# Two-layer backbone: attention and state-space mixers with gated convolutional feed-forward blocks

A Trainium2 kernel in Tile, and a series of changes to it. Each change is traced through the code, then its result is given.

The kernel keeps four 128-row residual tiles `X` in SBUF and runs attention, a feed-forward block, a state-space block and a second feed-forward block over them. Weights arrive by DMA as `wr` tiles, `wsplit` divides each into a float32r high and low part on ScalarE and VectorE, and `mm3` multiplies with three TensorE products into PSUM banks. `down` makes an output projection in two column halves; its second pass runs one token group `lead` steps behind the other, with weights in four `wh`/`wl` slots plus any `spare` pairs. `Dots` computes the first feed-forward block's gates and the modulation vectors of later blocks by kept VectorE reductions, interleaved with the first feed-forward block, and `Filler` generators feed TensorE between phases. Semaphores and slots are derived from tile accesses, while `keep` holds chosen instructions in program order.

## The inputs

The reference program's inputs, by name, type and shape:

~~~text
x: float32 [1, 256, 1024]
c: float32 [1, 1024]
ctx: float32 [1, 256, 1024]
c_ctx: float32 [1024]
ada_w: float32 [2, 1024, 6144]
ada_b: float32 [2, 6144]
norm_w: float32 [2, 4, 1024]
attn_w_in: float32 [1, 1024, 1536]
pool_w: float32 [1, 4, 64, 64]
pool_scale: float32 [1, 256]
q_gain: float32 [1, 128]
k_gain: float32 [1, 128]
attn_w_out: float32 [1, 1024, 1024]
ssm_w_in: float32 [1, 1024, 5184]
ssm_conv_w: float32 [1, 3072, 4]
ssm_conv_b: float32 [1, 3072]
ssm_A_log: float32 [1, 2, 32]
ssm_dt_bias: float32 [1, 2, 32]
ssm_D: float32 [1, 32]
ssm_norm_w: float32 [1, 2048]
ssm_w_out: float32 [1, 2048, 1024]
ffn_w_up: float32 [2, 1024, 5632]
ffn_conv_w: float32 [2, 5632, 3]
ffn_conv_b: float32 [2, 5632]
ffn_w_down: float32 [2, 2816, 1024]
~~~

## The kernel

This version passes the check below. Parts that the changes do not touch are left out, as marked.

~~~python
from contextlib import ExitStack
import numpy as np
import concourse.bass as bass
import concourse.tile as tile
from concourse import mybir
from concourse._compat import with_exitstack
F32 = mybir.dt.float32
F32R = mybir.dt.float32r
AF = mybir.ActivationFunctionType
ALU = mybir.AluOpType
AX = mybir.AxisListType
PSUM = bass.MemoryType.PSUM
DRAM = bass.MemoryType.DRAM
P = 128
D = 1024
KD = 8
SEQ = 256
EPS = 1e-6
HD = 128
FF = 2816
KF = 22
LAT = (0, 1)
CTX = (2, 3)
class Lay:
    def __init__(self):
        self.at = {}
        self.n = 0
    def add(self, name, cols):
        self.at[name] = (self.n, cols)
        self.n += cols
def _layout(items):
    lay = Lay()
    for n, c in items:
        lay.add(n, c)
    return lay
L_ID = _layout([("ident", 128), ("cond", 16), ("nw00", 8), ("nw02", 8), ("nw10", 8), ("nw12", 8)])
L_AT = _layout([("cos", 256), ("sin", 256), ("qg", 128), ("qgs", 128), ("kg", 128), ("kgs", 128),
                ("psc", 2), ("poolw", 256)])
L_FF = _layout([("cw0", 132), ("cb0", 44), ("cw1", 132), ("cb1", 44)])
L_SS = _layout([("tri", 640), ("cw", 96), ("cb", 24), ("D", 16), ("nw", 16), ("dtb", 64), ("alog", 64)])
def host_arrays(inp):
# ... lines 42 to 44 left out
    def fm(v):
        return v.reshape(-1, P).T
    def bc(v):
        return np.broadcast_to(v.reshape(1, -1), (P, v.size))
    def up(w):
        n = w.shape[1] // P
        return np.ascontiguousarray(w.reshape(KD, P, n, P).transpose(2, 1, 0, 3).reshape(n, P, D))
    def mv(w):
        nk, nh = w.shape[0] // P, w.shape[1] // 512
        return np.ascontiguousarray(w.reshape(nk // 2, 2, P, nh, 512).transpose(3, 0, 2, 1, 4).reshape(nh, nk // 2, P, D))
# ... lines 55 to 97 left out
    col = np.tile(np.arange(64, dtype=f), rows)
# ... lines 99 to 124 left out
def tile_backbone(ctx: ExitStack, tc: tile.TileContext, ins, out, dbg=None):
    nc = tc.nc
    V, A, G, T = nc.vector, nc.scalar, nc.gpsimd, nc.tensor
    def in_order(*engines):
        return tc.manual_schedule(engines={e.engine for e in engines})
    keep = tc.keep_in_program_order
    dbg = dbg or {}
    cp = ctx.enter_context(tc.tile_pool(name="cp", bufs=1))
    wp = ctx.enter_context(tc.tile_pool(name="wp", bufs=4))
    hp = ctx.enter_context(tc.tile_pool(name="hp", bufs=1))
    rp = ctx.enter_context(tc.tile_pool(name="rp", bufs=5))
    tp = ctx.enter_context(tc.tile_pool(name="tp", bufs=14))
    sp = ctx.enter_context(tc.tile_pool(name="sp", bufs=4))
    pp = ctx.enter_context(tc.tile_pool(name="pp", bufs=5, space=PSUM))
    pa = ctx.enter_context(tc.tile_pool(name="pa", bufs=2, space=PSUM))
    dp = ctx.enter_context(tc.tile_pool(name="dp", bufs=2, space=DRAM))
    def bank():
        return pp.tile([P, 512], F32, tag="b", name="bank")
    def bank_c():
        return pa.tile([P, 512], F32, tag="c", bufs=1, name="bankc")
    def bank_a():
        return pa.tile([P, 512], F32, tag="a", bufs=2, name="banka")
    class Filler:
        def __init__(self):
            self.q = []
        def add(self, gen):
            self.q.append(gen)
        def step(self, us):
            while us > 0 and self.q:
                try:
                    us -= next(self.q[0])
                except StopIteration:
                    self.q.pop(0)
        def drain(self):
            self.step(1e9)
    fl = Filler()
    def big(shape, dt, name):
        return rp.tile(shape, dt, tag="r16", name=name)
    def tmp(shape, dt=F32, name="tmp"):
        return tp.tile(shape, dt, tag="t2", name=name)
    def tmq(shape, dt=F32):
        return tp.tile(shape, dt, tag="t1", bufs=6, name="tmq")
    pid = cp.tile([P, L_ID.n], F32, tag="pid", name="pid")
    nc.sync.dma_start(out=pid, in_=ins["pid"])
    def pidv(n):
        o, c = L_ID.at[n]
        return pid[:, o:o + c]
    ident = pidv("ident")
    X = []
    for t in range(4):
        X.append(cp.tile([P, D], F32, tag=f"x{t}", name=f"x{t}"))
    def load_x(t):
        nc.sync.dma_start(out=X[t], in_=ins["x" if t < 2 else "ctx"][(t % 2) * P:(t % 2 + 1) * P, :])
    load_x(0)
    load_x(1)
    mh = cp.tile([P, 8], F32, tag="mh", name="mh")
    G.memset(mh, -0.5)
    pff = cp.tile([P, L_FF.n], F32, tag="pff", name="pff")
    def ffv(n):
        o, c = L_FF.at[n]
        return pff[:, o:o + c]
    def wload(src):
        raw = wp.tile([P, D], F32, tag="wr", bufs=4, name="wr")
        nc.sync.dma_start(out=raw, in_=src)
        return raw
    def ada_raw():
        return wp.tile([P, D], F32, tag="wr", bufs=4, name="ar")
    def wsplit(src, dst=None, pin=False):
        raw = wload(src)
        hi = dst[0] if dst else wp.tile([P, D], F32R, tag="wh", bufs=4, name="wh")
        a = A.activation(out=hi, in_=raw, func=AF.Copy)
        if pin:
            keep(a)
        lo = dst[1] if dst else wp.tile([P, D], F32R, tag="wl", bufs=4, name="wl")
        V.tensor_tensor(out=lo, in0=raw, in1=hi.bitcast(F32), op=ALU.subtract)
        return hi, lo
    def mm3(ps, a, b, start, stop, pin=False):
        m = T.matmul(ps, a[0], b[0], start=start, stop=False)
        if pin:
            keep(m)
        T.matmul(ps, a[0], b[1], start=False, stop=False)
        T.matmul(ps, a[1], b[0], start=False, stop=stop)
    sc = cp.tile([P, KD, 2, 16], F32, tag="sc", name="sc")
    c2 = sp.tile([P, 2, KD], F32, tag="c2", bufs=1, name="c2")
    A.activation(out=c2, in_=pidv("cond").rearrange("p (s k) -> p s k", s=2), func=AF.Silu)
    V.tensor_copy(sc, c2.rearrange("p s k -> p k s").unsqueeze(3).to_broadcast([P, KD, 2, 16]))
    def ada_mm(ps, k, raws, o, n, last):
        for j in range(4):
            T.matmul(ps[32 * j:32 * j + 32, o:o + n], sc[:, k].rearrange("p a b -> p (a b)"), raws[j],
                     start=(k == 0), stop=last, skip_group_check=True, tile_position=(0, 32 * j))
# ... lines 215 to 242 left out
    def ada_sum(u, w):
        ps = bank_c()
        for k in range(0, KD, 2048 // (4 * w)):
# ... lines 246 to 257 left out
            if k + 2048 // (4 * w) == KD:
                bt = tmp([P, w])
                nc.sync.dma_start(out=bt, in_=ins["ada_b"][u, :, 0:w])
            yield 0.95
        sb = tmp([P, w])
# ... lines 263 to 265 left out
        for q in range(w // P):
            T.transpose(pt[:, q, :], sb[:, q * P:(q + 1) * P], ident)
        return sb, pt
    class Dots:
        ORDER = [(0, 0), (0, 1), (0, 2), (0, 3), (1, 0), (1, 1), (1, 2), (0, 4), (0, 5), (0, 6)]
        def __init__(self, pool):
            self.pool, self.gen, self.owed = pool, self.run(), -1.0
            self.cbs = {s: self.cond(s, hp.tile([P, D], F32, tag=f"gw{s}", bufs=1, name="gw")) for s in range(2)}
            self.pda = cp.tile([P, 80], F32, tag="pda", name="pda")
            nc.sync.dma_start(out=self.pda, in_=ins["pda"])
            self.gc = cp.tile([P, P], F32, tag="gc", name="gc")
            G.memset(self.gc, 0.0)
            self.late = []
        def cond(self, s, cb):
            keep(G.dma_start(out=cb, in_=ins["cc"][s].partition_broadcast(P)))
            return cb
        def wt(self):
            return self.pool.tile([P, D], F32, tag="wt", bufs=3, name="wt")
        def run(self):
            for s, p in self.ORDER:
                if p in (0, 4):
                    cb = self.cond(s, self.wt()) if p else self.cbs.pop(s)
                    keep(A.activation(out=cb, in_=cb, func=AF.Silu))
                shift = {1: f"S1a{s}", 4: "S1f0"}.get(p)
                dst = mod_tile(shift) if shift else sp.tile([P, 8], F32, tag="dots", bufs=4, name="dots")
                for k in range(KD):
                    wt = self.wt()
                    keep(G.dma_start(out=wt, in_=ins["ada_wt"][p * KD + k]))
                    keep(V.tensor_tensor_reduce(out=wt, in0=wt, in1=cb, scale=1.0, scalar=self.pda[:, p * KD + k:p * KD + k + 1],
                                                op0=ALU.mult, op1=ALU.add, accum_out=dst[:, k:k + 1]))
                    if k == 3:
                        self.turn()
                    yield
                if p in (2, 5):
                    n, w = (f"G1a{s}", "nw10") if p == 2 else ("G1f0", "nw12")
                    V.scalar_tensor_tensor(out=mod_tile(n), in0=dst, scalar=1.0, in1=pidv(w), op0=ALU.add, op1=ALU.mult)
                elif not shift:
                    i, o, n = {0: (s, 56, f"0f{s}"), 3: (2, 64, "1a0"), 6: (3, 72, "1f0")}[p]
                    V.tensor_tensor(out=self.gc[:, 32 * i:32 * i + 8], in0=dst, in1=self.pda[:, o:o + 8], op=ALU.mult)
                    self.late.append((i, n))
        def turn(self):
            if not self.late:
                return
            pt = bank_c()[:, :P]
            T.transpose(pt, self.gc, ident)
            for i, n in self.late:
                r = slice(32 * i, 32 * i + 8)
                row = tmq([P, P])
                A.activation(out=row[r], in_=pt[r], func=AF.Copy)
                dt = dp.tile([8, P], F32, tag=f"gd{n}", bufs=1, name="gd")
                G.dma_start(out=dt, in_=row[r])
                gws[n] = dt
            self.late = []
        def step(self, n):
            self.owed += n
            while self.owed >= 1.0:
                self.owed -= 1.0
                next(self.gen, None)
        def drain(self):
            for _ in self.gen:
                pass
            self.turn()
    dots = []
    mods = {}
    def mod_tile(n):
        t = cp.tile([P, 8], F32, tag="m" + n, name="m" + n)
        mods[n] = t
        return t
    gws = {}
    def gate_rows(sb, streams, n):
# ... lines 336 to 340 left out
        for s in streams:
            dt = dp.tile([2, 512], F32, tag=f"gd{n}{s}", bufs=1, name="gd")
# ... lines 343 to 346 left out
    def gate_load(n, s, slot):
        w = hp.tile([P, D], F32, tag=f"gw{slot}", bufs=1, name="gw")
        G.dma_start(out=w, in_=gws[f"{n}{s}"].rearrange("a b -> (a b)").partition_broadcast(P))
        gws[f"{n}{s}"] = w
# ... lines 351 to 366 left out
    def rsqrt(ss):
        n = ss.shape[1]
        r = sp.tile([P, n], F32, tag="rs", bufs=8, name="rs")
        G.tensor_tensor(out=r, in0=ss, in1=mh[:, :n], op=ALU.pow)
        return r
    BF16 = mybir.dt.bfloat16
    side = []
    def aside(n=1):
        for _ in range(n):
            if side:
                next(side[0], None)
    def normed(x):
        s2 = sp.tile([P, 2], F32, tag="ss2", bufs=8, name="ss2")
# ... lines 380 to 383 left out
        ss = sp.tile([P, 1], F32, tag="ss", bufs=8, name="ss")
# ... lines 385 to 389 left out
        return xn
    def make_h(tiles, h, gain, shift, base, stage=None, fill=(0.0, 0.0), stops=(), full=None):
        n = len(tiles) * P
        q = 512 // n
        xn = [normed(X[t]) for t in tiles]
        fl.step(fill[0])
        pss = [bank().rearrange("p (k t) -> p k t", k=q) for _ in range(KD // q)]
        for i, x in enumerate(xn):
            for k in range(KD):
                T.transpose(pss[k // q][:, k % q, i * P:(i + 1) * P], x[k // 4][:, (k % 4) * P:(k % 4 + 1) * P], ident)
            if i == 0:
                fl.step(fill[1])
        src = [pss[k // q][:, k % q] for k in range(KD)]
        if stage is not None:
            for kk in range(4):
                A.activation(out=stage[:, 2 * kk:2 * kk + 2, base:base + 256], in_=pss[kk], func=AF.Copy)
            src = [stage[:, k, base:base + 256] for k in range(KD)]
        yield
        for k in range(KD):
            if k in stops:
                yield
            g, sh = mods[gain][:, k:k + 1], mods[shift][:, k:k + 1]
            hi, lo = (a[:, k, base:base + n] for a in h)
            ht = full[k // 4][:, k % 4] if full else tmq([P, n])
            if k % 2 == 0:
                A.activation(out=hi, in_=src[k], func=AF.Identity, scale=g, bias=sh)
                V.tensor_scalar(out=ht, in0=src[k], scalar1=g, scalar2=sh, op0=ALU.mult, op1=ALU.add)
            else:
                A.activation(out=ht, in_=src[k], func=AF.Identity, scale=g, bias=sh)
                A.activation(out=hi, in_=ht, func=AF.Copy)
            V.tensor_tensor(out=lo, in0=ht, in1=hi.bitcast(F32), op=ALU.subtract)
    def run(*gens):
        for gen in gens:
            for _ in gen:
                pass
    def act_tiles(n):
        return big([P, KD, 512], F32R, n + "h"), big([P, KD, 512], F32R, n + "l")
    class Resid:
        def __init__(self, t, gate, pre=None):
            self.t, self.pre, self.gate = t, pre, gate
            self.gw = gws[gate + ("0" if t < 2 else "1")]
            self.s2 = sp.tile([P, 2], F32, tag="rss2", bufs=8, name="rss2")
            self.ys = {}
        def half(self, i, ps):
            y = tmp([P, 512])
            last = len(self.ys) == 1
            A.activation(out=tmq([P, 512], BF16) if last else y, in_=ps, func=AF.Square,
                         scale=self.pre[1] if self.pre else 1.0 / 32.0, accum_out=self.s2[:, i:i + 1])
            gw = self.gw[:, i * 512:(i + 1) * 512]
            if self.pre:
                V.scalar_tensor_tensor(out=y, in0=ps, scalar=self.pre[0], in1=gw, op0=ALU.mult, op1=ALU.mult)
            else:
                V.tensor_tensor(out=y, in0=ps, in1=gw, op=ALU.mult)
            self.ys[i] = y
            if not last:
                return
            ss = sp.tile([P, 1], F32, tag="ss", bufs=8, name="ss")
# ... lines 447 to 449 left out
            x = X[self.t]
            for j, yy in sorted(self.ys.items()):
                xj = x[:, j * 512:(j + 1) * 512]
                V.scalar_tensor_tensor(out=xj, in0=yy, scalar=r, in1=xj, op0=ALU.mult, op1=ALU.add)
            if self.gate in dbg:
                nc.sync.dma_start(out=dbg[self.gate][self.t * P:(self.t + 1) * P, :], in_=x)
    def down(name, act, nk, groups, gate, pre=None, lead=2, room=None, tick=None, end=None, pre_acts=0):
        src = ins[name]
        tiles = [t for g in groups for t in g]
        res = {}
        nkp = nk // 2
        class Acts:
            def __init__(self, g):
                self.c0, self.n, self.a = g[0] * P, len(g) * P, {}
            def __call__(self, k):
                q = 4 if self.n == P else 1
                k0 = k - k % q
                if k0 not in self.a:
                    self.a[k0] = act(k0, min(q, nk - k0), self.c0, self.n)
                return [a[:, k - k0] for a in self.a[k0]]
        def prod(pss, w, k, g, ak, pin=False):
            wk = [a[:, (k % 2) * 512:(k % 2) * 512 + 512] for a in w]
            for i, t in enumerate(g):
                mm3(pss[t], [a[:, i * P:(i + 1) * P] for a in ak], wk, k == 0, k == nk - 1, pin)
        ws = {}
        def ahead(i):
            if i not in ws and i < 2 * nkp:
                ws[i] = wsplit(src[i // nkp, i % nkp], spare.pop(0) if i >= nkp + 4 and spare else None, pin=i >= nkp)
        both = Acts(tiles)
        spare = []
        def first():
            pss = {t: (bank_a if len(tiles) == 2 or t in CTX else bank)() for t in tiles}
            acts = both
            for kp in range(nkp):
                ahead(kp)
                for k in (2 * kp, 2 * kp + 1):
                    ak = acts(k)
                    if k % 2 == 0:
                        ahead(kp + 1)
                    prod(pss, ws[kp], k, tiles, ak)
                    yield 0.65 * len(tiles)
                del ws[kp]
            first.pss = pss
        def second():
            def halves():
                for t in tiles:
                    res[t] = Resid(t, gate, pre(t) if pre else None)
                    res[t].half(0, first.pss[t])
            pss = {t: bank() for t in groups[0]}
            if room:
                spare.extend(room())
            acts = [Acts(g) for g in groups]
            def part(gi, kp):
                g = groups[gi]
                for k in (2 * kp, 2 * kp + 1):
                    prod(pss, ws[nkp + kp], k, g, acts[gi](k), tick is not None)
                    yield 0.65 * len(g)
            def rest():
                for kp in range(nkp - lead, nkp):
                    yield from part(1, kp)
            ahead(nkp)
            for step in range(nkp):
                ahead(nkp + step + 1)
                if tick:
                    tick()
                if step == 1:
                    halves()
                    pss.update({t: bank() for t in groups[1]})
                run(part(0, step))
                if step >= lead:
                    run(part(1, step - lead))
            if end:
                end()
            for k in range(nk - 2 * lead, min(nk, nk - 2 * lead + pre_acts)):
                acts[1](k)
            for t in groups[0]:
                res[t].half(1, pss[t])
            fl.add(rest())
            yield groups[0]
            fl.drain()
            for t in groups[1]:
# ... lines 531 to 534 left out
    def attention():
        with ExitStack() as es:
            ap_ = es.enter_context(tc.tile_pool(name="at", bufs=1))
            pat = ap_.tile([P, L_AT.n], F32, tag="pat", name="pat")
            def pv(n):
                o, c = L_AT.at[n]
                return pat[:, o:o + c]
# ... lines 542 to 565 left out
            for n in ("k", "q"):
                rc = ap_.tile([P, 2, P], F32, tag=n + "rc", name=n + "rc")
                rs = ap_.tile([P, 2, P], F32, tag=n + "rs", name=n + "rs")
# ... lines 569 to 576 left out
            vs = ap_.tile([P, 4, 256], F32, tag="vs", name="vs")
            def heads(ps, t, nh, kind, dst, h0):
# ... lines 579 to 581 left out
                ss = sp.tile([P, 4], F32, tag="ss4", bufs=4, name="ss4")
# ... lines 583 to 601 left out
                else:
                    V.tensor_tensor(out=ro[:, :nh], in0=qn[:, :nh],
                                    in1=pv(kind + "g").unsqueeze(1).to_broadcast([P, nh, P]), op=ALU.mult)
                def turn():
                    pt = bank().rearrange("p (h t) -> p h t", h=4)
                    for i in range(nh):
                        T.transpose(pt[:, i], ro[:, i], ident)
                    o = slice(t * P, (t + 1) * P)
                    A.activation(out=dst[0][:, h0:h0 + nh, o], in_=pt[:, :nh], func=AF.Copy)
                    V.tensor_tensor(out=dst[1][:, h0:h0 + nh, o], in0=pt[:, :nh],
                                    in1=dst[0][:, h0:h0 + nh, o].bitcast(F32), op=ALU.subtract)
                return turn
            def chunk(c):
                ws = ws0 if c == 0 else wnext + [wsplit(ins["w_in"][1, kp]) for kp in range(1, 4)]
                return lambda k, a, b: [w[:, (k % 2) * 512 + a:(k % 2) * 512 + b] for w in ws[k // 2]]
            def col(a, t):
                return [x[:, t * P:(t + 1) * P] for x in a]
# ... lines 619 to 621 left out
            def ada_step(a):
                next(a, None)
# ... lines 624 to 644 left out
            padded, pooled = [], []
            def last_chunk(turn):
                ws2 = [wsplit(ins["w_in"][2, kp]) for kp in range(4)]
                wk = lambda k, a, b: [w[:, (k % 2) * 512 + a:(k % 2) * 512 + b] for w in ws2[k // 2]]
# ... lines 649 to 702 left out
            class Att:
                def __init__(self, t, g):
                    self.t, self.g = t, g
                    self.keys = slice(0, 512) if t < 2 else slice(256, 512)
                    self.nkt = 4 if t < 2 else 2
                def scores(self):
                    t, g, nk = self.t, self.g, self.nkt * P
                    self.pe = []
                    for i in range(3):
# ... lines 712 to 714 left out
                        mx = sp.tile([P, 1], F32, tag="mx", bufs=8, name="mx")
# ... lines 716 to 718 left out
                        sm = sp.tile([P, 1], F32, tag="sm", bufs=8, name="sm")
# ... lines 720 to 722 left out
                        self.pe.append(e)
                def turn(self):
                    self.pts = []
                    for kt in range(self.nkt):
                        pt = bank()
                        for i in range(3):
                            T.transpose(pt[:, i * P:(i + 1) * P], self.pe[i][:, kt * P:(kt + 1) * P], ident)
                        sb = tmp([P, 384])
                        if kt % 2 == 0:
                            V.tensor_copy(sb, pt[:, :384])
                        else:
                            A.activation(out=sb, in_=pt[:, :384], func=AF.Copy)
                        self.pts.append(sb)
# ... lines 736 to 748 left out
            def out_split(half):
                return [wsplit(ins["w_out"][half, kp]) for kp in range(4)]
            def out_prod(half, ws, t, bk):
                ps = bk()
                for n, (k, m, i) in enumerate(order):
# ... lines 754 to 820 left out
    def dump_fm(n, a):
        for i in range(2):
            for k in range(KD):
                nc.sync.dma_start(out=dbg[n][i, k * P:(k + 1) * P, :], in_=a[i][:, k, :].bitcast(F32))
    def dump_x(n, tiles):
        if n in dbg:
            for t in tiles:
                nc.sync.dma_start(out=dbg[n][t * P:(t + 1) * P, :], in_=X[t])
    raws1 = []
    def ffn(l, prev, nt):
        N = nt * P
# ... lines 832 to 834 left out
        cb = ffv(f"cb{l}")
        def prod(ps, w, o, n):
            for k in range(KD):
                mm3(ps[:, o:o + n], [a[:, k * P:(k + 1) * P] for a in w], [a[:, k, o:o + n] for a in h], k == 0, k == KD - 1)
                yield 0.65 * n / 512
        early = [0, KF, 1, KF + 1]
        ews, eps, hs = [], [], []
        def lat_first():
            for m, bk in zip(early, (bank_a, bank_a, bank, bank)):
                ews.append(wsplit(ins[f"w_up{l}"][m]))
                eps.append(bk())
                yield from prod(eps[-1], ews[-1], 0, 256)
        full, rows = [], {}
        def counted(t, gen):
            rows[t] = 0
            for _ in gen:
                rows[t] += 1
                yield
# ... lines 853 to 890 left out
        def conv(ps, m):
            u = tmp([P, 512])
            A.activation(out=u[:, :N], in_=ps[:, :N], func=AF.Identity, scale=cw[:, m, 1:2], bias=cb[:, m:m + 1])
            u3 = u[:, :N].rearrange("p (s t) -> p s t", s=ns)
            p3 = ps[:, :N].rearrange("p (s t) -> p s t", s=ns)
            V.scalar_tensor_tensor(out=u3[:, :, 1:256], in0=p3[:, :, 0:255], scalar=cw[:, m, 0:1],
                                   in1=u3[:, :, 1:256], op0=ALU.mult, op1=ALU.add)
            V.scalar_tensor_tensor(out=u3[:, :, 0:255], in0=p3[:, :, 1:256], scalar=cw[:, m, 2:3],
                                   in1=u3[:, :, 0:255], op0=ALU.mult, op1=ALU.add)
            return u
        def glu(m, val, gate):
            A.activation(out=gate[:, :N], in_=gate[:, :N], func=AF.Silu)
            V.tensor_tensor(out=gT(m), in0=val[:, :N], in1=gate[:, :N], op=ALU.mult)
        us = []
        for i, (m, ps) in enumerate(zip(early, eps)):
            if ns == 2:
                run(prod(ps, ews[i], 256, 256))
            us.append(conv(ps, m))
        glu(0, us[0], us[1])
        glu(1, us[2], us[3])
        first = 2
        if ns == 2:
            es = ExitStack()
            dots.append(Dots(es.enter_context(tc.tile_pool(name="ar", bufs=3))))
        def gsplit(k, m, c0, n):
            g = gts[k // per][:, k % per:k % per + m, c0:c0 + n]
            mk = tmp if m * n > 256 else tmq
            hi, lo = tmp([P, m, n], F32R), mk([P, m, n], F32R)
            A.activation(out=hi, in_=g, func=AF.Copy)
            V.tensor_tensor(out=lo, in0=g, in1=hi.bitcast(F32), op=ALU.subtract)
            return hi, lo
        def room():
            xw = [big([P, 4, D], F32R, "xw") for _ in range(2)]
            return [(xw[i // 2][:, 2 * (i % 2)], xw[i // 2][:, 2 * (i % 2) + 1]) for i in range(4)]
        def end():
            dots[0].drain()
            es.close()
        down_first, down_second = down(f"w_dn{l}", gsplit, KF, [LAT, CTX] if ns == 2 else [(0,), (1,)], f"{l}f",
                                       **(dict(tick=lambda: dots[0].step(0.8), end=end, lead=5, room=room, pre_acts=4) if ns == 2 else {}))
        for m in range(first, KF):
            us = []
            if m == KF - 1:
                down_first.split(2 + l)
            for mm in (m, m + KF):
                w = wsplit(ins[f"w_up{l}"][mm])
                ps = bank()
                run(prod(ps, w, 0, N))
                us.append(conv(ps, mm))
                if ns == 2:
                    dots[0].step(1.43)
            glu(m, *us)
        fl.drain()
        if ns == 2:
            gate_load("0f", 0, 0)
            gate_load("0f", 1, 1)
        for _ in down_first():
            if ns == 2:
                dots[0].step(0.7)
                if not dots[0].gen.gi_frame:
                    dots[0].turn()
        yield from down_second()
    def ssm(prev):
        with ExitStack() as es:
            g = next(prev)
            ap_ = es.enter_context(tc.tile_pool(name="ss", bufs=1))
            pss = ap_.tile([P, L_SS.n], F32, tag="pss", name="pss")
            nc.sync.dma_start(out=pss, in_=ins["pss"])
            def pv(n):
                o, c = L_SS.at[n]
                return pss[:, o:o + c]
            tri = pv("tri").rearrange("p (i c) -> p i c", i=5)
            le, ge, gt_, lt, ones = (tri[:, i] for i in range(5))
            cw = pv("cw").rearrange("p (m j) -> p m j", j=4)
            cb_ = pv("cb")
            hh = act_tiles("h1")
            def proj(ps, m, N, w=None, nxt=None):
                w = w or wsplit(ins["w_sin"][m])
                for k in range(KD):
                    if nxt and k in nxt:
                        nxt[k]()
                    mm3(ps[:, :N], [a[:, k * P:(k + 1) * P] for a in w], [a[:, k, :N] for a in hh], k == 0, k == KD - 1)
                    yield 0.65 * N / 512
            def conv(*a):
                for f in conv_steps(*a):
                    f()
            def conv_steps(ps, ch, ns, u, cw=cw, cb_=cb_):
                N = 256 * ns
# ... lines 978 to 980 left out
                def tap(j, sh):
                    if sh > 0:
                        a, b = u3[:, :, sh:256], p3[:, :, 0:256 - sh]
                    else:
                        a, b = u3[:, :, 0:256 + sh], p3[:, :, -sh:256]
                    V.scalar_tensor_tensor(out=a, in0=b, scalar=cw[:, ch, j:j + 1], in1=a, op0=ALU.mult, op1=ALU.add)
                def last():
                    if cw is not cwh:
                        A.activation(out=u, in_=u, func=AF.Silu)
                        return
                    th = tmp([P, 512])
                    A.activation(out=th[:, :N], in_=u, func=AF.Tanh)
                    A.activation(out=th[:, :N], in_=th[:, :N], func=AF.Copy, bias=1.0)
                    G.tensor_tensor(out=u, in0=u, in1=th[:, :N], op=ALU.mult)
                return [lambda: tap(1, 1), lambda: tap(0, 2), lambda: tap(3, -1), last]
            cwh = ap_.tile([P, 120], F32, tag="cwh", name="cwh")
# ... lines 997 to 1001 left out
            zearly = {}
            def z_tile(j, t2=False, w=None, nxt=None):
                zp = (bank_a if t2 and j != 1 else bank)()
                yield from proj(zp, 10 + 2 * j, 256, w, nxt)
                zs = (tmp if t2 else tmq)([P, 256])
                A.activation(out=zs, in_=zp[:, :256], func=AF.Tanh, scale=0.5)
                V.scalar_tensor_tensor(out=zs, in0=zs, scalar=1.0, in1=zp[:, :256], op0=ALU.add, op1=ALU.mult)
                zearly[j] = zs
            def c_first():
                for j in range(3):
                    yield from z_tile(j, True, wsplit(ins["w_sin"][10 + 2 * j]))
                for g in range(4):
                    ps = (bank_a, bank)[g % 2]()
                    yield from proj(ps, 5 + g, 256, wsplit(ins["w_sin"][5 + g]))
                    conv(ps, 20 + g, 1, bct[1][:, g])
            run(make_h(LAT, hh, "G1a0", "S1a0", 0, fill=(6.0, 1.0)))
            for g in prev:
                if g == CTX:
                    b = big([P, 4096], F32, "bct")
                    bct += [b[:, 0:2048].rearrange("p (g t) -> p g t", g=4), b[:, 2048:3072].rearrange("p (g t) -> p g t", g=4),
                            b[:, 3072:4096].rearrange("p (g t n) -> p g t n", g=4, t=2)]
                    fl.add(c_first())
                    run(make_h(CTX, hh, "G1a1", "S1a1", 256, fill=(9.0, 1.0)))
                    fl.drain()
            BT, CT, Bk = bct
            def projd(m, N):
                ps = (bank, bank_a)[m % 2]()
                run(proj(ps, m, N))
                return ps
            ps = projd(0, 512)
            dts = tmp([P, 512])
            A.activation(out=dts, in_=ps, func=AF.Copy)
            pt = bank().rearrange("p (t c) -> p t c", t=4)
            for t in range(4):
                T.transpose(pt[:, t], dts[:, t * P:(t + 1) * P], ident)
            def t64(name):
                return ap_.tile([P, 4, 64], F32, tag=name, name=name)
# ... lines 1039 to 1072 left out
            ex = ap_.tile([P, 448], F32, tag="ex", name="ex")
            A.activation(out=ex, in_=cs[:, :448], func=AF.Exp)
            EX = ex[:, 0:128].rearrange("p (i h) -> p i h", h=32)
            WS = ex[:, 128:384].rearrange("p (d t h) -> p t d h", d=2, t=4)
            ET = ex[:, 384:448].rearrange("p (d h) -> p d h", d=2)
            VX = ap_.tile([P, 2, 64], F32, tag="VX", name="VX").rearrange("p t (d h) -> p t d h", d=2)
            dt4 = dt.rearrange("p t (d h) -> p t d h", d=2)
            V.tensor_tensor(out=VX, in0=dt4[:, 2:4], in1=WS[:, 2:4], op=ALU.mult)
            XC = ap_.tile([P, 2, 32], F32, tag="XC", name="XC")
# ... lines 1082 to 1085 left out
            LW = ap_.tile([72, 4, P], F32R, tag="LW", name="LW")
# ... lines 1087 to 1094 left out
            for d in range(2):
                for c in range(2):
# ... lines 1097 to 1099 left out
                    mm(cl[:, i], ld[:, c, d].rearrange("p r h -> p (r h)"), ident, False, i == 3)
            def head_rows(hi, lo, src, scale):
                nh = tmp([64, 4, P], F32R)
                A.activation(out=hi, in_=src[0:32], func=AF.Copy, scale=scale)
                A.activation(out=nh[32:64], in_=src[32:64], func=AF.Copy, scale=scale)
                V.scalar_tensor_tensor(out=lo, in0=src[32:64], scalar=scale, in1=nh[32:64].bitcast(F32), op0=ALU.mult,
                                       op1=ALU.subtract)
# ... lines 1107 to 1113 left out
            def b_conv(g):
                conv(projd(1 + g, 512), 16 + g, 2, BT[:, g])
            def b_turn(g):
                pt = bank()
                for t in range(2):
                    T.transpose(pt[:, t * P:(t + 1) * P], BT[:, g, 256 + t * P:256 + (t + 1) * P], ident)
                A.activation(out=Bk[:, g], in_=pt[:, :256].rearrange("p (t n) -> p t n", t=2), func=AF.Copy)
# ... lines 1121 to 1123 left out
            acc = ap_.tile([P, 256], F32, tag="acc", name="acc")
            G.memset(acc, 0.0)
            def gsplit(k, m, c0, n):
                g = gt[:, k:k + m, c0:c0 + n]
                mk = tmp if m * n > 256 else tmq
                hi, lo = tmp([P, m, n], F32R), mk([P, m, n], F32R)
                A.activation(out=hi, in_=g, func=AF.Copy)
                V.tensor_tensor(out=lo, in0=g, in1=hi.bitcast(F32), op=ALU.subtract)
                return hi, lo
            wsp = {}
            def ahead(m):
                return lambda: wsp.__setitem__(m, wsplit(ins["w_sin"][m]))
# ... lines 1136 to 1149 left out
            def stream():
                for j in range(1, 16):
                    yield from inputs(j)
            cbs = {}
            def group_products(g):
# ... lines 1155 to 1157 left out
                CB = tmp([P, 2, 256])
                A.activation(out=CB, in_=pc, func=AF.Copy)
                CM = [tmp([P, 2, 2, P]) for _ in range(2)]
# ... lines 1161 to 1165 left out
            def decay_exp(j):
                for c in range(2):
# ... lines 1168 to 1171 left out
                    M = tmp([P, 2, 2, P])
                    V.tensor_scalar(out=M, in0=pm, scalar1=88.0, scalar2=None, op0=ALU.min)
                    A.activation(out=M, in_=M, func=AF.Exp)
                    decays[j, c] = M
            def decay_sum(j):
                Ms = []
                CM = cbs[j // 4][1]
                for c in range(2):
                    M = decays.pop((j, c))
                    V.tensor_tensor(out=M, in0=M, in1=CM[c], op=ALU.mult)
                    G.tensor_tensor(out=M[:, 0], in0=M[:, 0], in1=M[:, 1], op=ALU.add)
                    Ms.append(M[:, 0])
                decays[j] = Ms
            run(inputs(0))
            fl.add(stream())
            for g in range(4):
                b_turn(g)
            decay_exp(0)
            group_products(0)
            decay_sum(0)
            done = {}
            def finish(j):
                xs, yc = done.pop(j)
                for c in range(2):
                    T.matmul(py[0][:, c * P:(c + 1) * P], yc[:, c], ident, start=False, stop=True, skip_group_check=True)
                y = tmq([P, 256])
                o, _ = L_SS.at["D"]
                V.scalar_tensor_tensor(out=y, in0=xs[:, 0:256], scalar=pss[:, o + j:o + j + 1], in1=py[0][:, :256],
                                       op0=ALU.mult, op1=ALU.add)
                o, _ = L_SS.at["nw"]
                V.tensor_tensor(out=y, in0=y, in1=zearly[j], op=ALU.mult)
                A.activation(out=gt[:, j], in_=y, func=AF.Copy, scale=pss[:, o + j:o + j + 1])
                G.tensor_tensor(out=y, in0=y, in1=y, op=ALU.mult)
                G.tensor_tensor(out=acc, in0=acc, in1=y, op=ALU.add)
            py = [None]
            gate_load("1a", 0, 0)
            gate_load("1f", 0, 1)
            def room():
                aw = big([P, 4, D], F32, "uw")
                for i, m in enumerate((0, KF, 1, KF + 1)):
                    nc.sync.dma_start(out=aw[:, i], in_=ins["w_up1"][m])
                raws1.append(aw)
                xw = [big([P, 4, D], F32R, "xw") for _ in range(2)]
                return [(xw[i // 2][:, 2 * (i % 2)], xw[i // 2][:, 2 * (i % 2) + 1]) for i in range(4)]
            first, second = down("w_sout", gsplit, 16, [(0,), (1,)], "1a",
                                 pre=lambda t: (rr[0][:, t:t + 1], rr[1][:, t:t + 1]), lead=6, room=room, pre_acts=16)
            fl.add(first())
            for j in range(16):
                g = j // 4
                hs = slice(2 * j, 2 * j + 2)
                xs = state.pop(j)
                CB = cbs[g][0]
                pt = bank().rearrange("p (t h q) -> p t h q", t=4, h=2)
                for t in range(4):
                    T.transpose(pt[:, t].rearrange("p h q -> p (h q)"), xs[:, t * P:(t + 1) * P], ident)
                XD = tmp([P, 2, 2, 2, 64])
                for d in range(2):
                    V.tensor_tensor(out=XD[:, d], in0=pt[:, 2:4], in1=VX[:, :, d, hs].unsqueeze(3).to_broadcast([P, 2, 2, 64]),
                                    op=ALU.mult)
                XL = tmq([P, 2, 2, 64])
                A.activation(out=XL, in_=pt[:, 0:2], func=AF.Copy)
                XW = tmq([P, 2, 2, 64])
                for d in range(2):
                    V.tensor_tensor(out=XW[:, d], in0=pt[:, d], in1=XC[:, d, hs].unsqueeze(2).to_broadcast([P, 2, 64]),
                                    op=ALU.mult)
                fl.step(2.6)
                if j:
                    finish(j - 1)
# ... lines 1240 to 1251 left out
                if j < 15:
                    decay_exp(j + 1)
                fl.step(2.6 if j else 3.9)
                pi = bank().rearrange("p (i c) -> p i c", i=4)
                for d in range(2):
                    for c in range(2):
                        far = c != d
                        T.matmul(pi[:, 2 * d + c], CT[:, g, c * P:(c + 1) * P], hc[:, 1 if far else 0, d], start=True,
                                 stop=not far)
                        if far:
                            T.matmul(pi[:, 2 * d + c], CB[:, d, c * P:(c + 1) * P],
                                     XW[:, d].rearrange("p h q -> p (h q)"), start=False, stop=True)
                yi = tmp([P, 4, 2, 64])
                V.tensor_tensor(out=yi, in0=pi.rearrange("p i (h q) -> p i h q", h=2),
# ... lines 1266 to 1268 left out
                done[j] = xs, yf[:, 0]
                py[0] = bank_c()
                Ms = decays.pop(j)
                for c in range(2):
                    o = slice(c * P, (c + 1) * P)
                    for i in range(2):
                        T.matmul(py[0][64 * i:64 * i + 64, o], XL[:, c, i], Ms[c][:, i], start=(c == 0), stop=False,
                                 skip_group_check=True, tile_position=(0, 64 * i))
                if j < 15:
                    decay_sum(j + 1)
                if j < 15:
                    while j + 1 not in zearly or j + 1 not in state:
                        fl.step(0.1)
                    fl.step(1.3)
            fl.step(2.0)
            finish(15)
            fl.step(5.0)
            pr = bank()
            for t in LAT:
                T.matmul(pr[:, 2 * t:2 * t + 2], acc[:, t * P:(t + 1) * P], ones[:, 0:2], start=True, stop=True)
            ss = sp.tile([P, 2], F32, tag="ss2", bufs=8, name="ss2")
            V.tensor_scalar(out=ss, in0=pr[:, 0:4:2], scalar1=1.0 / 8192.0, scalar2=EPS, op0=ALU.mult, op1=ALU.add)
            r = rsqrt(ss)
            V.tensor_scalar(out=r, in0=r, scalar1=0.5, scalar2=None, op0=ALU.mult)
            r32 = sp.tile([P, 2], F32, tag="rs", bufs=8, name="rs")
            V.tensor_scalar(out=r32, in0=r, scalar1=1.0 / 32.0, scalar2=None, op0=ALU.mult)
            rr = (r, r32)
            fl.drain()
            yield from second()
    f0 = ffn(0, attention(), 4)
    for _ in ffn(1, ssm(f0), 2):
        pass
    for t in LAT:
        for i in range(2):
            c = slice(i * 512, (i + 1) * 512)
            nc.sync.dma_start(out=out[t * P:(t + 1) * P, c], in_=X[t][:, c])
def kernel(**inputs):
    import concourse.bacc as bacc
    from concourse.bass_utils import run_bass_kernel_spmd
    arrays = host_arrays(inputs)
    nc = bacc.Bacc("TRN2", target_bir_lowering=False, num_devices=1)
    aps = {n: nc.dram_tensor("in_" + n, a.shape, mybir.dt.from_np(a.dtype), kind="ExternalInput").ap()
           for n, a in arrays.items()}
    o = nc.dram_tensor("out", (SEQ, D), F32, kind="ExternalOutput").ap()
    with tile.TileContext(nc) as tc:
        tile_backbone(tc, aps, o)
    r = run_bass_kernel_spmd(nc, [{"in_" + n: a for n, a in arrays.items()}], core_ids=[0])
    return r.results[0]["out"].reshape(1, SEQ, D)
~~~

## The check

Each version is built for the chip and then run in the instruction-level simulator with its race detector on. The run must end, and the outputs must be finite and agree with the reference within bounds. A version can fail by a data race (a PSUM bank conflict among them), a semaphore race, a deadlock, NaN or inf, wrong values, a read of memory that it has not written, or a refusal by the build. The simulator fills memory that was never written with NaN and refuses most reads of bytes that still belong to an earlier tile. Tile gives a tile its slot at its first write; tiles of one tag take their slots in the order in which the code first writes them, while other ready work may be reordered; a deadlock over slots is found when the kernel is built.

## Change 1, to the kernel above

~~~diff
--- before.py
+++ after.py
@@ -277,7 +277,7 @@
             G.memset(self.gc, 0.0)
             self.late = []
         def cond(self, s, cb):
-            keep(G.dma_start(out=cb, in_=ins["cc"][s].partition_broadcast(P)))
+            keep(nc.sync.dma_start(out=cb, in_=ins["cc"][s].partition_broadcast(P)))
             return cb
         def wt(self):
             return self.pool.tile([P, D], F32, tag="wt", bufs=3, name="wt")
@@ -290,7 +290,7 @@
                 dst = mod_tile(shift) if shift else sp.tile([P, 8], F32, tag="dots", bufs=4, name="dots")
                 for k in range(KD):
                     wt = self.wt()
-                    keep(G.dma_start(out=wt, in_=ins["ada_wt"][p * KD + k]))
+                    keep(nc.sync.dma_start(out=wt, in_=ins["ada_wt"][p * KD + k]))
                     keep(V.tensor_tensor_reduce(out=wt, in0=wt, in1=cb, scale=1.0, scalar=self.pda[:, p * KD + k:p * KD + k + 1],
                                                 op0=ALU.mult, op1=ALU.add, accum_out=dst[:, k:k + 1]))
                     if k == 3:
@@ -453,19 +453,19 @@
                 V.scalar_tensor_tensor(out=xj, in0=yy, scalar=r, in1=xj, op0=ALU.mult, op1=ALU.add)
             if self.gate in dbg:
                 nc.sync.dma_start(out=dbg[self.gate][self.t * P:(self.t + 1) * P, :], in_=x)
-    def down(name, act, nk, groups, gate, pre=None, lead=2, room=None, tick=None, end=None, pre_acts=0):
+    def down(name, act, nk, groups, gate, pre=None, lead=2, room=None, tick=None, end=None, pre_acts=0, ring=None):
         src = ins[name]
         tiles = [t for g in groups for t in g]
         res = {}
         nkp = nk // 2
         class Acts:
             def __init__(self, g):
-                self.c0, self.n, self.a = g[0] * P, len(g) * P, {}
+                self.c0, self.n, self.a, self.make = g[0] * P, len(g) * P, {}, act
             def __call__(self, k):
                 q = 4 if self.n == P else 1
                 k0 = k - k % q
                 if k0 not in self.a:
-                    self.a[k0] = act(k0, min(q, nk - k0), self.c0, self.n)
+                    self.a[k0] = self.make(k0, min(q, nk - k0), self.c0, self.n)
                 return [a[:, k - k0] for a in self.a[k0]]
         def prod(pss, w, k, g, ak, pin=False):
             wk = [a[:, (k % 2) * 512:(k % 2) * 512 + 512] for a in w]
@@ -499,10 +499,29 @@
             if room:
                 spare.extend(room())
             acts = [Acts(g) for g in groups]
+            if ring:
+                space = ring()
+                turn = iter([space[i % len(space)] for i in range(2 * nk)])
+                for a in acts:
+                    a.make = lambda k0, m, c0, n: act(k0, m, c0, n, next(turn))
+            def nxt(gi, k):
+                order = rows
+                i = order.index((gi, k)) + 2
+                if i < len(order) and not (order[i][0] == 1 and order[i][1] >= nk - 2 * lead + pre_acts):
+                    acts[order[i][0]](order[i][1])
+            rows = []
+            for step in range(nkp):
+                rows += [(0, 2 * step), (0, 2 * step + 1)]
+                if step >= lead:
+                    rows += [(1, 2 * (step - lead)), (1, 2 * (step - lead) + 1)]
+            rows += [(1, k) for k in range(nk - 2 * lead, nk)]
             def part(gi, kp):
                 g = groups[gi]
                 for k in (2 * kp, 2 * kp + 1):
-                    prod(pss, ws[nkp + kp], k, g, acts[gi](k), tick is not None)
+                    ak = acts[gi](k)
+                    if ring:
+                        nxt(gi, k)
+                    prod(pss, ws[nkp + kp], k, g, ak, tick is not None)
                     yield 0.65 * len(g)
             def rest():
                 for kp in range(nkp - lead, nkp):
@@ -912,21 +931,27 @@
         if ns == 2:
             es = ExitStack()
             dots.append(Dots(es.enter_context(tc.tile_pool(name="ar", bufs=3))))
-        def gsplit(k, m, c0, n):
+        def gsplit(k, m, c0, n, to=None):
             g = gts[k // per][:, k % per:k % per + m, c0:c0 + n]
             mk = tmp if m * n > 256 else tmq
-            hi, lo = tmp([P, m, n], F32R), mk([P, m, n], F32R)
-            A.activation(out=hi, in_=g, func=AF.Copy)
-            V.tensor_tensor(out=lo, in0=g, in1=hi.bitcast(F32), op=ALU.subtract)
+            hi, lo = to or (tmp([P, m, n], F32R), mk([P, m, n], F32R))
+            a = A.activation(out=hi, in_=g, func=AF.Copy)
+            v = V.tensor_tensor(out=lo, in0=g, in1=hi.bitcast(F32), op=ALU.subtract)
+            if to:
+                keep(a)
+                keep(v)
             return hi, lo
         def room():
-            xw = [big([P, 4, D], F32R, "xw") for _ in range(2)]
-            return [(xw[i // 2][:, 2 * (i % 2)], xw[i // 2][:, 2 * (i % 2) + 1]) for i in range(4)]
+            xw = [big([P, 4, D], F32R, "xw") for _ in range(1)]
+            return [(xw[i // 2][:, 2 * (i % 2)], xw[i // 2][:, 2 * (i % 2) + 1]) for i in range(2)]
+        def ring():
+            a = big([P, 8, 2, 1, 256], F32R, "ring")
+            return [(a[:, i, 0], a[:, i, 1]) for i in range(8)]
         def end():
             dots[0].drain()
             es.close()
         down_first, down_second = down(f"w_dn{l}", gsplit, KF, [LAT, CTX] if ns == 2 else [(0,), (1,)], f"{l}f",
-                                       **(dict(tick=lambda: dots[0].step(0.8), end=end, lead=5, room=room, pre_acts=4) if ns == 2 else {}))
+                                       **(dict(tick=lambda: dots[0].step(0.8), end=end, lead=3, room=room, pre_acts=4, ring=ring) if ns == 2 else {}))
         for m in range(first, KF):
             us = []
             if m == KF - 1:
~~~

The change moves the `cond` and `wt` loads to the sync queue and feeds the second pass of `down` from an eight-slot `ring` filled two rows ahead with kept splits, with one `xw` tile and `lead=3`. Two things are to be checked: whether every pinned `wsplit` gets a `wh`/`wl` slot without waiting on later kept work, and whether each `ring` slot is rewritten only after its last matmul.

In `second` for `w_dn0`, `nkp` is 11 and `lead=3`. Each step calls `ahead(nkp + step + 1)` first and `part(1, step - lead)` last. `room` now yields two pairs, so weights 0 to 3 take `wh`, 4 and 5 pop `spare`, and 6 to 10 return to `wh`. Weights 6 to 9, split at steps 5 to 8, inherit the slots of 0 to 3, freed at steps 3 to 6. Weight 10 is split at step 9 and needs a slot from 6, 7, 8 or 9. The first to end is weight 6, at `part(1, 6)`, the close of that same step.

A `ring` slot returns after eight fills, made at most three rows ahead, so each refill is coded at least five rows after its readers. That place holds.

The first does not. In step 9 `keep(a)` for weight 10 precedes the kept split of row (1, 12), which `nxt` makes at k = 18, both on ScalarE. Weight 10 waits for `part(1, 6)`, whose matmuls read row (1, 12), which waits behind weight 10. The circle is closed.

Verdict: it deadlocks.

Result: the version deadlocked.

~~~text
DeadlockException: Deadlock detected!
Tile gw_5854 (needed by I-5855, InstDMACopy from kernel.py::349) is waiting for a slot of tag 'gw0' of pool 'hp' (bufs=1); all of that tag's slots are held by gw_4105.
Tile wh_4923 (needed by I-4924, InstActivation from kernel.py::195) is waiting for a slot of tag 'wh' (without tag= or offset=, a tile's tag is its name) of pool 'wp' (bufs=4); all of that tag's slots are held by wh_4762, wh_4803, wh_4844, wh_4882.
Tile wr_5298 (needed by I-5299, InstDMACopy from kernel.py::188) is waiting for a slot of tag 'wr' (without tag= or offset=, a tile's tag is its name) of pool 'wp' (bufs=4); all of that tag's slots are held by wr_4921, wr_5195, wr_5229, wr_5263.
If the tiles on a line above must be live at the same time, raise bufs= for their tag or give some of them another tag.
[cut]
~~~

## Change 2, to the kernel above

~~~diff
--- before.py
+++ after.py
@@ -284,7 +284,7 @@
         def run(self):
             for s, p in self.ORDER:
                 if p in (0, 4):
-                    cb = self.cond(s, self.wt()) if p else self.cbs.pop(s)
+                    cb = self.cond(s, self.wt()) if p else self.cbs[s]
                     keep(A.activation(out=cb, in_=cb, func=AF.Silu))
                 shift = {1: f"S1a{s}", 4: "S1f0"}.get(p)
                 dst = mod_tile(shift) if shift else sp.tile([P, 8], F32, tag="dots", bufs=4, name="dots")
@@ -502,7 +502,7 @@
             def part(gi, kp):
                 g = groups[gi]
                 for k in (2 * kp, 2 * kp + 1):
-                    prod(pss, ws[nkp + kp], k, g, acts[gi](k), tick is not None)
+                    prod(pss, ws[nkp + kp], k, g, acts[gi](k), True)
                     yield 0.65 * len(g)
             def rest():
                 for kp in range(nkp - lead, nkp):
@@ -945,9 +945,7 @@
             gate_load("0f", 1, 1)
         for _ in down_first():
             if ns == 2:
-                dots[0].step(0.7)
-                if not dots[0].gen.gi_frame:
-                    dots[0].turn()
+                dots[0].step(0.4)
         yield from down_second()
     def ssm(prev):
         with ExitStack() as es:
@@ -1021,7 +1019,7 @@
                     bct += [b[:, 0:2048].rearrange("p (g t) -> p g t", g=4), b[:, 2048:3072].rearrange("p (g t) -> p g t", g=4),
                             b[:, 3072:4096].rearrange("p (g t n) -> p g t n", g=4, t=2)]
                     fl.add(c_first())
-                    run(make_h(CTX, hh, "G1a1", "S1a1", 256, fill=(9.0, 1.0)))
+                    run(make_h(CTX, hh, "G1a1", "S1a1", 256, fill=(6.0, 1.0)))
                     fl.drain()
             BT, CT, Bk = bct
             def projd(m, N):
@@ -1214,7 +1212,7 @@
                 xw = [big([P, 4, D], F32R, "xw") for _ in range(2)]
                 return [(xw[i // 2][:, 2 * (i % 2)], xw[i // 2][:, 2 * (i % 2) + 1]) for i in range(4)]
             first, second = down("w_sout", gsplit, 16, [(0,), (1,)], "1a",
-                                 pre=lambda t: (rr[0][:, t:t + 1], rr[1][:, t:t + 1]), lead=6, room=room, pre_acts=16)
+                                 pre=lambda t: (rr[0][:, t:t + 1], rr[1][:, t:t + 1]), lead=6, room=room, pre_acts=8)
             fl.add(first())
             for j in range(16):
                 g = j // 4
~~~

The change pins the second-pass matmuls of every `down`, keeps `cbs` entries, drops the `turn()` call during `down_first`, and retunes three pacing numbers, including `pre_acts=8` for `w_sout`. Two things are to be checked: whether the matmuls now kept in order for `w_sout` and `w_dn1` can all obtain operands without a circular wait, and whether every `gws` row is written before its `gate_load` reads it.

For `w_sout`, `nkp` is 8: weights 0 to 3 take the four `wh`/`wl` slots and 4 to 7 the four `spare` pairs, so none replaces another. With `pre_acts=8`, group 1's splits for k = 4 to 11 precede `rest()`. Only the split at k = 12 falls inside it, and the four `t2` tiles before it are read by `part(1, 2)` to `part(1, 5)`, coded earlier. `w_dn1` has no `room` and `lead=2`: weight s + 1, split at step s, takes the slot of weight s - 3, whose `part(1, s - 3)` ended step s - 1. The kept matmuls wait only on earlier code.

`step(1.43)` runs 40 times from `owed` = -1.0, giving 56 resumptions before `gate_load("0f", ...)`. `turn()` writes `0f0` at the 12th, `1a0` at the 36th and `0f1` at the 44th; the 56th is the last reduction reading the `gw1` condition tile, so that slot frees. `1f0` is written when `end()` calls `drain()`, which ends with `turn()`. `ssm` loads it only after `next(prev)` has passed `end()`.

Verdict: it passes the check.

Result: the version passed the check.

## Change 3, to the kernel above

~~~diff
--- before.py
+++ after.py
@@ -1201,7 +1201,7 @@
                 o, _ = L_SS.at["nw"]
                 V.tensor_tensor(out=y, in0=y, in1=zearly[j], op=ALU.mult)
                 A.activation(out=gt[:, j], in_=y, func=AF.Copy, scale=pss[:, o + j:o + j + 1])
-                G.tensor_tensor(out=y, in0=y, in1=y, op=ALU.mult)
+                A.activation(out=y, in_=y, func=AF.Square)
                 G.tensor_tensor(out=acc, in0=acc, in1=y, op=ALU.add)
             py = [None]
             gate_load("1a", 0, 0)
@@ -1272,7 +1272,7 @@
                 for c in range(2):
                     o = slice(c * P, (c + 1) * P)
                     for i in range(2):
-                        T.matmul(py[0][64 * i:64 * i + 64, o], XL[:, c, i], Ms[c][:, i], start=(c == 0), stop=False,
+                        T.matmul(py[0][64 * i:64 * i + 64, o], XL[:, c, i], Ms[c][:, i], start=(c == 0), stop=(c == 1),
                                  skip_group_check=True, tile_position=(0, 64 * i))
                 if j < 15:
                     decay_sum(j + 1)
@@ -1299,9 +1299,10 @@
     for _ in ffn(1, ssm(f0), 2):
         pass
     for t in LAT:
-        for i in range(2):
-            c = slice(i * 512, (i + 1) * 512)
-            nc.sync.dma_start(out=out[t * P:(t + 1) * P, c], in_=X[t][:, c])
+        cuts = ((0, 512), (512, 768), (768, 1024)) if t else ((0, 512), (512, 1024))
+        for a, b in cuts:
+            eng = nc.scalar if a == 512 and t else nc.sync
+            eng.dma_start(out=out[t * P:(t + 1) * P, a:b], in_=X[t][:, a:b])
 def kernel(**inputs):
     import concourse.bacc as bacc
     from concourse.bass_utils import run_bass_kernel_spmd
~~~

The change squares `y` on ScalarE in `finish`, sets `stop` on the second-chunk products into `py[0]`, and stores the last output tile in three pieces over two queues. Two things are to be checked: whether the `start=False` products in `finish` still add onto `py[0]` after that `stop`, and whether `y` is overwritten only after the `gt` copy has read it and before `acc` adds it.

The head products write `py[0]` with `start=(c == 0)`. Each `i` covers 64 partitions, two whole quadrants, so at c = 0 both starts together clear the bank's bits on all 128 partitions. The c = 1 products find their columns clear, overwrite them and set the bits. The Trainium skill's PSUM page states that `last_mm` has no observable effect and that bits stay set until the next `first_mm` there. Nothing with a start touches this tile before `finish`, because `py[0] = bank_c()` for the next head is coded after `finish(j - 1)`. The `start=False` products therefore add onto both chunks.

`y` is complete after the VectorE multiply by `zearly[j]`. The `gt[:, j]` copy and the in-place `AF.Square` are both on ScalarE, whose queue is strict FIFO, and the tracked write-after-read puts the square second. The GpSimd add into `acc` reads `y` through a tracked dependency on that square, which stands in for y times y.

The stores cut columns 0, 512, 768 and 1024, covering `X[1]` once, after its final writes.

Verdict: it passes the check.

Result: the version passed the check.

## Change 4, to the kernel above

~~~diff
--- before.py
+++ after.py
@@ -277,24 +277,26 @@
             G.memset(self.gc, 0.0)
             self.late = []
         def cond(self, s, cb):
-            keep(G.dma_start(out=cb, in_=ins["cc"][s].partition_broadcast(P)))
+            keep(nc.sync.dma_start(out=cb, in_=ins["cc"][s].partition_broadcast(P)))
             return cb
         def wt(self):
             return self.pool.tile([P, D], F32, tag="wt", bufs=3, name="wt")
         def run(self):
             for s, p in self.ORDER:
                 if p in (0, 4):
-                    cb = self.cond(s, self.wt()) if p else self.cbs.pop(s)
+                    cb = self.cbs.pop(s)
                     keep(A.activation(out=cb, in_=cb, func=AF.Silu))
                 shift = {1: f"S1a{s}", 4: "S1f0"}.get(p)
                 dst = mod_tile(shift) if shift else sp.tile([P, 8], F32, tag="dots", bufs=4, name="dots")
                 for k in range(KD):
                     wt = self.wt()
-                    keep(G.dma_start(out=wt, in_=ins["ada_wt"][p * KD + k]))
+                    keep(nc.sync.dma_start(out=wt, in_=ins["ada_wt"][p * KD + k]))
                     keep(V.tensor_tensor_reduce(out=wt, in0=wt, in1=cb, scale=1.0, scalar=self.pda[:, p * KD + k:p * KD + k + 1],
                                                 op0=ALU.mult, op1=ALU.add, accum_out=dst[:, k:k + 1]))
                     if k == 3:
                         self.turn()
+                    if (s, p, k) == (1, 2, 4):
+                        self.cbs[0] = self.cond(0, self.wt())
                     yield
                 if p in (2, 5):
                     n, w = (f"G1a{s}", "nw10") if p == 2 else ("G1f0", "nw12")
@@ -474,7 +476,8 @@
         ws = {}
         def ahead(i):
             if i not in ws and i < 2 * nkp:
-                ws[i] = wsplit(src[i // nkp, i % nkp], spare.pop(0) if i >= nkp + 4 and spare else None, pin=i >= nkp)
+                q = (i - nkp) % (4 + len(spare)) - 4
+                ws[i] = wsplit(src[i // nkp, i % nkp], spare[q] if i >= nkp and q >= 0 else None, pin=i >= nkp)
         both = Acts(tiles)
         spare = []
         def first():
~~~

The change moves the `Dots` loads to the sync queue, reloads the first condition row early into a `wt` tile, and picks `spare` weight pairs by a cyclic index instead of popping them. Two things are to be checked: whether the early `cond` tile leaves the kept loads and reductions enough `wt` slots to proceed, and whether `spare[q]` is never rewritten before the matmuls of its earlier weights are issued.

At (s, p, k) = (1, 2, 4), the 53rd resumption, `self.cond(0, self.wt())` takes one of three `wt` slots: the one freed by the reduction at k = 2. From then on the loads have two slots. The load at k = 5 takes the slot of k = 3, k = 6 that of k = 4, and each later one waits for the reduction two places earlier. The condition tile is read until the 80th reduction and is never asked to leave. Its `Silu` runs at the 57th resumption, where `self.cbs.pop(s)` finds the entry. The kept loads and reductions wait only backwards. No `yield` is added, so 40 calls of `step(1.43)` still finish the 56th reduction, the last on `gw1`, before `gate_load` asks for that slot.

In the first pass `spare` is empty, so q is always negative. For `w_dn0` the period is 8: weights 4 to 7 give q = 0 to 3, and weights 8 to 10 go back to `wh`. For `w_sout` `nkp` is 8; `w_dn1` has no spares. Each `spare[q]` is written once. Weights 8 to 10, split at steps 7 to 9, follow `part(1, 0)` to `part(1, 2)` at steps 5 to 7.

Verdict: it passes the check.

Result: the version passed the check.
